# A change to a kernel

A Trainium2 kernel in raw Bass. Each change is traced through the code before it is run; then its result is given, and at the end why.

## The inputs

From the reference program:

~~~python
D_MODEL = 2048
BATCH = 1
SEQ = 256
DEPTH = 2
N_A_LAYERS = DEPTH // 2
N_B_LAYERS = DEPTH - N_A_LAYERS
RWKV_HEAD = 64
RWKV_HEADS = D_MODEL // RWKV_HEAD
D_DECAY_LORA = max(32, int(round(1.8 * D_MODEL ** 0.5 / 32)) * 32)
D_AAA_LORA = max(32, int(round(1.8 * D_MODEL ** 0.5 / 32)) * 32)
D_GATE_LORA = max(32, int(round(0.6 * D_MODEL ** 0.8 / 32)) * 32)
GN_EPS = 64e-5
MOBA_HEAD_DIM = 128
MOBA_HEADS = D_MODEL // MOBA_HEAD_DIM
MOBA_BLOCK = 256
MOBA_TOPK = 3
MOBA_Q_CHUNK = 32
NEG = -1e30
D_FF = ((8 * D_MODEL // 3 + 255) // 256) * 256
ALPHA = (2 * DEPTH) ** 0.25
BETA = (8 * DEPTH) ** -0.25
LN_EPS = 1e-5
kernel_name = "yoco_rwkv7_moba_deepnorm"
_drawn_inputs = setup_inputs
def setup_inputs(seed: int = 0) -> dict:
    key = jax.random.key(seed)
    ks = iter(jax.random.split(key, 40))
    f32 = jnp.float32
    D, F, H, N = D_MODEL, D_FF, RWKV_HEADS, RWKV_HEAD
    A, Bn = N_A_LAYERS, N_B_LAYERS
    HD = MOBA_HEADS * MOBA_HEAD_DIM
    def dense(shape, fan_in, scale=1.0):
        return jax.random.normal(next(ks), shape, f32) * (scale * fan_in ** -0.5)
    def noise(shape, s):
        return jax.random.normal(next(ks), shape, f32) * s
    ratio = jnp.arange(D, dtype=f32) / (D - 1)
    w0_base = -6.0 + 5.0 * ratio ** 0.85 + 0.5
    return {
        "x": jax.random.normal(next(ks), (BATCH, SEQ, D), f32),
        "a_mix": jax.random.uniform(next(ks), (A, 6, D), f32, 0.1, 0.9),
        "a_w_r": dense((A, D, D), D),
        "a_w_k": dense((A, D, D), D),
        "a_w_v": dense((A, D, D), D),
        "a_w_o": dense((A, D, D), D, BETA),
        "a_w0": w0_base[None, :] + noise((A, D), 0.1),
        "a_w1": dense((A, D, D_DECAY_LORA), D, 0.1),
        "a_w2": dense((A, D_DECAY_LORA, D), D_DECAY_LORA, 0.1),
        "a_a0": noise((A, D), 0.1),
        "a_a1": dense((A, D, D_AAA_LORA), D, 0.1),
        "a_a2": dense((A, D_AAA_LORA, D), D_AAA_LORA, 0.1),
        "a_g1": dense((A, D, D_GATE_LORA), D),
        "a_g2": dense((A, D_GATE_LORA, D), D_GATE_LORA),
        "a_k_k": 0.85 + noise((A, D), 0.02),
        "a_k_a": 1.0 + noise((A, D), 0.02),
        "a_r_k": -0.04 + noise((A, H, N), 0.02),
        "a_lnx_w": 1.0 + noise((A, D), 0.02),
        "a_lnx_b": noise((A, D), 0.02),
        "kv_w_k": dense((D, HD), D),
        "kv_w_v": dense((D, HD), D),
        "b_w_q": dense((Bn, D, HD), D),
        "b_w_o": dense((Bn, HD, D), HD, BETA),
        "ffn_w_gate": dense((DEPTH, D, F), D),
        "ffn_w_up": dense((DEPTH, D, F), D),
        "ffn_w_down": dense((DEPTH, F, D), F, BETA),
        "ln1_w": 1.0 + noise((DEPTH, D), 0.02),
        "ln1_b": noise((DEPTH, D), 0.02),
        "ln2_w": 1.0 + noise((DEPTH, D), 0.02),
        "ln2_b": noise((DEPTH, D), 0.02),
    }
def setup_inputs(seed=0):
    import zlib
    import numpy as np
    out = dict(_drawn_inputs(seed))
    spreads = {}
    factors = {'a_w1': 8.0,
     'a_w2': 8.0,
     'a_a0': 5.771,
     'a_a1': 8.0,
     'a_a2': 8.0,
     'a_k_k': 8.0,
     'a_k_a': 8.0,
     'a_r_k': 7.811,
     'a_lnx_w': 8.0,
     'a_lnx_b': 8.0}
    for name, (base, spread) in spreads.items():
        noise = np.random.default_rng([zlib.crc32(name.encode()), seed]).standard_normal(out[name].shape)
        drawn = base * np.exp(spread * noise) if base else spread * noise
        out[name] = __import__('jax').numpy.asarray(drawn.astype(out[name].dtype))
    for name, factor in factors.items():
        out[name] = (out[name] * factor).astype(out[name].dtype)
    return out
~~~

## The kernel

This version passes the check below. Parts that the changes do not touch are left out, as marked.

~~~python
from contextlib import ExitStack
import numpy as np
import concourse.bass as bass
from concourse import mybir
F32 = mybir.dt.float32
F32R = mybir.dt.float32r
ALU = mybir.AluOpType
ACT = mybir.ActivationFunctionType
AX = mybir.AxisListType
P = 128
D = 2048
T = 256
TT = T // P
KT = D // P
NB = 512
# ... lines 16 to 25 left out
HD = 64
CHUNK = 64
PAIRS = D // P
LEVELS = 6
HEADS = 16
DEPTH = 2
ALPHA = float((2 * DEPTH) ** 0.25)
LN_EPS = 1e-5
GN_EPS = 64e-5
# ... lines 35 to 42 stand in the diff
    s, t = i[:, None], i[None, :]
    same = s // CHUNK == t // CHUNK
# ... lines 45 to 51 stand in the diff
    for l in range(LEVELS):
        m = 2 ** l
        a, b = (s, t) if l else (t, s)
        c[:, C_LM + l * P:C_LM + (l + 1) * P] = (s == t) | ((a // (2 * m) == b // (2 * m)) & (a // m % 2 == 1) & (b // m % 2 == 0))
    c[:, C_BD:C_BD + P] = s // HD == t // HD
    cap = np.where(t <= s, 3e38, NEG / SCALE)
    c[:, C_CAP:C_CAP + P] = cap
    c[:, C_CAP + P:C_CAP + 2 * P] = 3e38
    c[:, C_CAP + 2 * P:C_CAP + 3 * P] = cap
# ... lines 61 to 70 left out
class Count:
# ... lines 72 to 78 left out
    def enter(self, i, per):
        self.start, self.per = self.n, per
        self.base = i * per + self.start
        self.n = 0
# ... lines 83 to 85 left out
def trunk(nc, x, rows, rwkv_rows, lora, w, consts, ln_rows, y):
    with ExitStack() as ctx:
# ... lines 88 to 102 left out
        gsm = sb("gsm", [P, 5, 8])
# ... lines 104 to 114 left out
        ps = ctx.enter_context(nc.psum_tensor("ps", [P, 8, NB], F32))
        def carve(base, at, *shape):
            n = int(np.prod(shape))
            v = base[:, at:at + n]
# ... lines 119 to 121 left out
            return v.rearrange(f"p ({' '.join(names)}) -> p {' '.join(names)}", **{q: n for q, n in zip(names[:-1], shape[:-1])})
        KB = 256
        K_ = carve(big, 0, TT, D)
        L_ = carve(big, 16 * KB, TT, D)
# ... lines 126 to 129 left out
        R_ = carve(big, 40 * KB, TT, D)
        V_ = carve(big, 56 * KB, TT, D)
# ... lines 132 to 139 left out
        g1 = carve(big, 40 * KB, KT, LG)
        w2 = carve(big, 0, D)
        a2 = carve(big, 8 * KB, D)
        g2 = carve(big, 88 * KB, 2, D)
        places = [[a2t, 0, 8192], [big, 104 * KB, 124 * KB], [big, 36 * KB, 40 * KB], [big, 32 * KB, 34 * KB]]
        def tmp(*shape):
            n = int(np.prod(shape))
# ... lines 147 to 153 stand in the diff
                self.bank = 4 * n
                self.G = tmp(2, 2, 4, P)
                self.Z, self.XT = tmp(4, P), tmp(4, P)
                self.Ls, self.Vs = tmp(TT, P), tmp(TT, P)
                self.bh, self.kh = tmp(TT, P), tmp(TT, P)
                self.arT = tmp(TT, 2, P)
                self.bkT = tmp(2, 2, TT, P)
                PP = tmp(3, TT, P)
# ... lines 162 to 174 stand in the diff
        bsum = sb("bsum", [P, TT, 2 * PAIRS])
        npar = [carve(big, (104 + 6 * n) * KB, 3, NB) for n in range(2)]
        ntmp = carve(big, 36 * KB, TT, NB)
        H = carve(common, 0, TT, D)
        Zn = carve(common, 16 * KB, TT, D)
        ltmp = carve(common, 32 * KB, 2, KC, T)
        gtmp = carve(common, 32 * KB, TT, NB)
# ... lines 182 to 203 left out
        names = ("ls_set cum_made decay_done rt_done tr_made arT_set bkT_set g_made g_raw g_set z_made z_set x_made x_set "
                 "xt_made xt_set av_made av_set uh_made u_set wt_made wt_set pu_made ps_made s_set y_made y_set")
        lq = [{n: sem(f"lane{s}_{n}") for n in names.split()} for s in range(2)]
        par_in, zz_done, zeros_set, idle_set, y_normed, pool_step = (sem(n) for n in ("par_in", "zz_done", "zeros_set", "idle_set", "y_normed", "pool_step"))
# ... lines 208 to 214 left out
        al = [{n: sem(f"heads{s}_{n}") for n in anames.split()} for s in range(2)]
# ... lines 216 to 218 left out
        def _(sp):
# ... lines 220 to 253 left out
            yv = y[0].rearrange("(t p) d -> p t d", p=P)
            for b in range(NJ):
                cs = slice(b * NB, (b + 1) * NB)
                sp.wait_ge(h_done, 3 * TT + b + 1)
                sp.dma_start(yv[:, :, cs], H[:, :, cs]).then_inc(y_out, 16)
            sp.wait_ge(y_out, 16 * NJ)
        @block.gpsimd
        def _(pool):
# ... lines 262 to 264 left out
            def wait_aside(k, ready, value):
                pool.wait_ge(ready, value)
                nc.gpsimd.tensor_tensor(idle[:, k:k + 1], idle[:, 0:1], idle[:, 0:1], ALU.mult)
            nc.gpsimd.dma_start(ident[:], consts[:, C_ID:C_ID + P]).then_inc(id_in, 16)
            for b in range(NJ):
                cs = slice(b * NB, (b + 1) * NB)
                nc.gpsimd.dma_start(xn[:, :, cs], xv[:, :, cs]).then_inc(x_in[b], 16)
# ... lines 272 to 280 left out
            pool.wait_ge(mix_done, 3 * (KT // KC))
            for n in range(NJ):
                if n >= 2:
                    pool.wait_ge(nk_done, n - 1)
                nc.gpsimd.dma_start(npar[n % 2], rwkv_rows[0:3, n * NB:(n + 1) * NB].partition_broadcast(P)).then_inc(npar_in[n % 2], 16)
            pool.wait_ge(chunk_used, 12 * CJ)
            nc.gpsimd.dma_start(a2t[:, 0:C_CAP - C_TI], consts[:, C_TI:C_CAP]).then_inc(masks_in, 16)
# ... lines 288 to 296 stand in the diff
                    pstep.up(ins)
                    wait_aside(k, pool_step, pstep.now())
                cs = bass.ds(i * (2 * P), 2 * P)
                yv, vv = R_[:, :, cs], V_[:, :, cs].rearrange("p t (h i) -> p t h i", i=HD)
                pool.wait_ge(lq[0]["y_set"], i + 1)
                wait_aside(1, lq[1]["y_set"], i + 1)
                nc.gpsimd.tensor_tensor(vv, vv, bsum[:, :, bass.ds(i * 4, 4)].unsqueeze(3).broadcast_to([P, TT, 4, HD]), ALU.mult)
                pool.wait_ge(par_in, i * 16 + 16)
                wait_aside(2, y_normed, i + 1)
                then(3, nc.gpsimd.tensor_tensor(yv, yv, par[:, 0].unsqueeze(1).broadcast_to([P, TT, 2 * P]), ALU.mult))
                then(4, nc.gpsimd.tensor_tensor(yv, yv, par[:, 1].unsqueeze(1).broadcast_to([P, TT, 2 * P]), ALU.add))
                nc.gpsimd.tensor_tensor(yv, yv, V_[:, :, cs], ALU.add).then_inc(zz_done, 1)
            def mask_products(i):
                for ln, q in zip(lanes, lq):
                    pool.wait_ge(q["g_raw"], i + 1)
                    for n, x in ((1, 0), (1, 1), (0, 1)):
                        m = ln.G[:, n, x]
                        last = nc.gpsimd.tensor_tensor(m, m, mask_ar[:, x * P:(x + 1) * P].unsqueeze(1).broadcast_to([P, 4, P]), ALU.mult)
# ... lines 315 to 317 left out
            with pool.Fori(0, PAIRS // 2 - 1) as i:
                pstep.enter(i, 2)
# ... lines 320 to 322 left out
                load_par(bass.ds(i * (2 * P) + 2 * P, 2 * P))
                pstep.leave(PAIRS // 2 - 1)
            for q in lq:
                pool.wait_ge(q["rt_done"], PAIRS // 2)
# ... lines 327 to 335 left out
            nc.gpsimd.dma_start(cap, consts[:, C_CAP:C_END]).then_inc(cap_in, 16)
            def stage(i, s, which):
                cs = bass.ds(i * (4 * P) + 2 * s * P, 2 * P)
                if which == "qk":
                    nc.gpsimd.tensor_copy(stg[s][:, 0], Qn[:, :, cs])
                    nc.gpsimd.tensor_copy(stg[s][:, 1], Kn[:, :, cs]).then_inc(al[s]["qk_staged"], 1)
                else:
                    nc.gpsimd.tensor_copy(stg[s][:, 2], Vn[:, :, cs]).then_inc(al[s]["v_staged"], 1)
# ... lines 344 to 356 left out
        def _(pe):
            mm, tr = nc.tensor.matmul, nc.tensor.transpose
# ... lines 359 to 410 left out
            for n, (m, buf) in enumerate(((w1, L_), (a1, A_))):
                mx = buf.rearrange("p t (k n) -> p (t k) n", n=T)
                for k in range(KT):
                    pe.wait_ge(lmix_done, n * KT + k + 1)
                    last = mm(ps[0:LR, 4 + n, 0:T], m[:, k, :], mx[:, k, :], start=(k == 0), stop=(k == KT - 1))
                last.then_inc(lora1_made, 1)
            pe.wait_ge(g1_in, 16)
            mx = L_.rearrange("p t (k n) -> p (t k) n", n=T)
            for k in range(KT):
                pe.wait_ge(lmix_done, 2 * KT + k + 1)
                for m in range(2):
                    last = mm(ps[:, 6 + m, 0:T], g1[:, k, m * P:(m + 1) * P], mx[:, k, :], start=(k == 0), stop=(k == KT - 1))
# ... lines 423 to 426 left out
            for n in range(2 * NJ):
# ... lines 428 to 430 left out
                for t in range(TT):
                    last = mm(ps[:, 4 + 2 * (n % 2) + t, :], h[0:LR + 1, t * P:(t + 1) * P],
# ... lines 433 to 437 left out
                job(c + CJ, j // 2, 1, KT, ahi, alo)
                jobs(c + 2 * CJ, j + 2, NJ - 2, KT, ahi, alo)
            for b in range(2):
                pe.wait_ge(bank_free[b], 7)
            def rows_of(c):
                return c // 2, slice((c % 2) * CHUNK, (c % 2 + 1) * CHUNK)
            def blocks(out, lhs, rhs, **kw):
# ... lines 445 to 463 stand in the diff
                        for n, src in enumerate((ln.at, ln.rt)):
                            tr(ps[:, b + 2, (t * 2 + n) * P:(t * 2 + n + 1) * P], src[:, t, :], ident[:])
                    for n, src in enumerate((ln.bh, ln.kh)):
                        for t in range(TT):
                            last = tr(ps[:, b + 3, (n * TT + t) * P:(n * TT + t + 1) * P], src[:, t, :], ident[:])
                    last.then_inc(q["tr_made"], 1)
                for ln, q, b in both:
                    pe.wait_ge(q["arT_set"], one)
                    pe.wait_ge(q["bkT_set"], one)
# ... lines 473 to 477 left out
                for l in range(1, LEVELS):
                    for ln, q, b in both:
                        pe.wait_ge(q["xt_set"], i * LEVELS + l)
                        if l == 1:
                            pe.wait_ge(q["g_raw"], one)
# ... lines 483 to 485 left out
                    if l == 4:
                        for ln, q, b in both:
                            pe.wait_ge(q["g_set"], one)
                            blocks(lambda j: ps[:, b + 2, j * HD:(j + 1) * HD], lambda j: ln.G[:, 1, 0, j, :], v_of(ln.Vs)).then_inc(q["av_made"], 1)
                    for ln, q, b in both:
                        pe.wait_ge(q["x_set"], i * (LEVELS - 1) + l)
                        blocks(lambda j: ps[:, b, j * P:(j + 1) * P], lambda j: ln.G[:, 0, 0, j, :], lambda j: ln.X[:, j, :]).then_inc(q["z_made"], 1)
                    for ln, q, b in both:
                        pe.wait_ge(q["z_set"], i * (LEVELS - 1) + l)
                        blocks(lambda j: ps[:, b + 3, j * P:(j + 1) * P], lambda j: ln.Z[:, j, :], lambda j: ln.XT[:, j, :]).then_inc(q["xt_made"], 1)
                for ln, q, b in both:
                    pe.wait_ge(q["xt_set"], one * LEVELS)
                    for t in range(TT):
                        for h in range(2):
                            last = mm(ps[h * HD:(h + 1) * HD, b + 1, t * P:(t + 1) * P], ln.at[:, t, h * HD:(h + 1) * HD],
                                      ln.XT[:, 2 * h + t, :], start=True, stop=True)
                    last.then_inc(q["wt_made"], 1)
                    pe.wait_ge(q["av_set"], one)
                    blocks(lambda j: v_of(ps[:, b + 2, T:2 * T].rearrange("p (t c) -> p t c", t=TT))(j), lambda j: ln.XT[:, j, :],
                           lambda j: ln.AV[:, j, :]).then_inc(q["uh_made"], 1)
                def y_part(ln, b, n, rhs, j, **kw):
                    t, hh = j % 2, slice((j // 2) * HD, (j // 2 + 1) * HD)
                    return mm(ps[:, b + 3, t * P + hh.start:t * P + hh.stop], ln.G[:, n, 1, j, :], rhs[:, t, hh], skip_group_check=True, **kw)
# ... lines 509 to 519 stand in the diff
                    for ln, q, b in both:
                        if c:
                            if c < 3:
                                mm(ps[:, b + 2, 0:P], ident[:], ln.S[:, c - 1, :], start=True, stop=False)
                                mm(ps[:, b + 2, 0:P], ln.kh[rc, t, :], ln.Vs[rc, t, :], start=False, stop=False)
                            mm(ps[rc, b + 3, t * P:(t + 1) * P], ln.arT[:, t, 1, rc], ln.S[:, c - 1, :],
                               start=False, stop=False, skip_group_check=True)
                    for ln, q, b in both:
                        pe.wait_ge(q["u_set"], i * 4 + (c + 1))
                        if c == 0:
                            mm(ps[:, b + 2, 0:P], ln.kh[rc, t, :], ln.Vs[rc, t, :], start=True, stop=False)
                        if c < 3:
                            mm(ps[:, b + 2, 0:P], ln.bh[rc, t, :], ln.U[rc, t, :], start=False, stop=True).then_inc(q["ps_made"], 1)
                    if c % 2:
                        for ln, q, b in both:
                            y_part(ln, b, 0, ln.U, t, start=False, stop=False)
# ... lines 536 to 544 stand in the diff
            for n in range(NJ):
                if n >= 2:
                    pe.wait_ge(gated, n - 1)
                for t in range(TT):
                    for k in range(2):
                        last = mm(ps[:, 4 + 2 * (n % 2) + t, :], hg[:, k, t * P:(t + 1) * P], g2[:, k, n * NB:(n + 1) * NB], start=(k == 0), stop=(k == 1))
                last.then_inc(gate_made, 1)
# ... lines 552 to 561 left out
            def ffn(layer):
# ... lines 563 to 571 left out
                with pe.Fori(0, FB - 1) as i:
# ... lines 573 to 585 left out
            with pe.Fori(0, HEADS // 4) as i:
                one = i + 1
                lane = [(al[s], 4 * s, stg[s], QKT[s], Sm[s], PT[s]) for s in range(2)]
                for q, b, st, qkt, sm, pt in lane:
                    pe.wait_ge(q["qk_staged"], one)
# ... lines 591 to 594 left out
                for q, b, st, qkt, sm, pt in lane:
                    pe.wait_ge(q["qkt_set"], one)
# ... lines 597 to 600 left out
                for q, b, st, qkt, sm, pt in lane:
                    pe.wait_ge(q["p_normed"], one)
# ... lines 603 to 606 left out
                for q, b, st, qkt, sm, pt in lane:
                    pe.wait_ge(q["pt_set"], one)
                    pe.wait_ge(q["v_staged"], one)
# ... lines 610 to 619 left out
        def _(act):
            A = nc.scalar.activation
            def split_hi(c, u, n):
                for ch in range(n):
# ... lines 624 to 627 left out
                    nc.scalar.copy(whi[:, s], raw[:, s]).then_inc(hi_done, 1)
            for g in range(KT // KC):
                act.wait_ge(xt_made, g + 1)
                nc.scalar.copy(xT[:, g * KC:(g + 1) * KC, 1:T + 1], ps[:, 4 + g % 4, :].rearrange("p (k t) -> p k t", k=KC)).then_inc(xt_copied, 1)
            act.wait_ge(rows_made, 2)
            nc.scalar.copy(mixT[:], ps[:, 0, 0:6 * KT]).then_inc(bank_free[0], 1)
            nc.scalar.copy(lnT[:], ps[:, 2, 0:P]).then_inc(bank_free[1], 1)
            split_hi(0, 0, RING)
            act.wait_ge(lora1_made, 1)
            A(hw[0:LR], ps[0:LR, 4, 0:T], ACT.Tanh).then_inc(lora1_copied, 1)
            act.wait_ge(lora1_made, 2)
            nc.scalar.copy(ha[0:LR], ps[0:LR, 5, 0:T]).then_inc(lora1_copied, 1)
            act.wait_ge(lora1_made, 3)
            for m in range(2):
                A(hg[:, m], ps[:, 6 + m, 0:T], ACT.Sigmoid).then_inc(lora1_copied, 1)
            for n in range(2 * NJ):
                act.wait_ge(lora2_made, n + 1)
                dst = (L_, A_)[n // NJ][:, :, (n % NJ) * NB:(n % NJ + 1) * NB]
                A(dst, ps[:, 4 + 2 * (n % 2):6 + 2 * (n % 2), :], ACT.Sigmoid).then_inc(lora2_copied, 1)
            def project(c0, n, dst, col=0):
                with act.Fori(0, n // 2) as i:
                    for b in range(2):
                        split_hi(i * (2 * CJ) + (c0 + b * CJ + RING), i * (2 * CJ // RING) + (c0 + b * CJ + RING) // RING, CJ)
                        act.wait_ge(chunk_used, i * (2 * CJ) + (c0 + (b + 1) * CJ))
                        nc.scalar.copy(dst[:, :, bass.ds(i * (2 * NB) + (col + b * NB), NB)], ps[:, 2 * b:2 * b + 2, :]).then_inc(bank_free[b], 1)
            def project_v(c0):
                for b in range(NJ):
# ... lines 655 to 657 left out
                    A(ntmp, KN_[:, :, b * NB:(b + 1) * NB], ACT.Square).then_inc(sq_done, 1)
                    split_hi(c + RING, c // RING + 1, RING)
                    act.wait_ge(chunk_used, c0 + (b + 1) * CJ)
                    nc.scalar.copy(V_[:, :, b * NB:(b + 1) * NB], ps[:, 2 * (b % 2):2 * (b % 2) + 2, :]).then_inc(bank_free[b % 2], 1)
            for n, dst in enumerate((K_, R_, V_)):
                for g in range(KT // KC):
                    act.wait_ge(mix_done, n * (KT // KC) + g + 1)
                    nc.scalar.copy(ahi[:, g * KC:(g + 1) * KC], mtmp[:, g % 2]).then_inc(mixhi_done, 1)
                if n < 2:
                    project(n * NJ * CJ, NJ, dst)
                else:
                    project_v(n * NJ * CJ)
# ... lines 670 to 690 stand in the diff
                    for h in range(2):
                        hh = slice(h * HD, (h + 1) * HD)
                        last = nc.scalar.copy(ln.bkT[hh, :, h], ps[hh, b + 3, :].rearrange("p (a t b) -> p a t b", a=2, t=TT))
                    last.then_inc(q["bkT_set"], 1)
                for ln, q, b in both:
                    act.wait_ge(q["g_made"], one * 2)
                    for n, x in ((0, 1), (1, 0), (1, 1)):
                        last = nc.scalar.copy(ln.G[:, n, x], ps[:, b + 2 * n + x, :].rearrange("p (j c) -> p j c", j=4))
                    last.then_inc(q["g_raw"], 1)
                for l in range(1, LEVELS):
                    if l == 4:
                        for ln, q, b in both:
                            act.wait_ge(q["av_made"], one)
                            nc.scalar.copy(ln.AV, ps[:, b + 2, 0:T].rearrange("p (a b) -> p a b", a=4)).then_inc(q["av_set"], 1)
# ... lines 705 to 720 stand in the diff
            def quiet_jobs(c0, n, kt, last=False):
                per = kt // KC
                rounds = n // 2 - (1 if last else 0)
                if rounds:
                    with act.Fori(0, rounds) as i:
                        split_hi(i * (2 * per) + (c0 + RING), i * (2 * per // RING) + (c0 + RING) // RING, 2 * per)
                if last:
                    c = c0 + rounds * 2 * per + RING
                    split_hi(c, c // RING, 2 * per - RING)
            def norm_affine(n):
                for g in range(KT // KC):
# ... lines 732 to 734 left out
                    for k2 in range(KC):
                        k = g * KC + k2
                        ins = A(ltmp[:, g % 2, k2], ps[:, 4 + g % 4, k2 * T:(k2 + 1) * T], ACT.Identity,
                                scale=lnT[:, (n * 2) * KT + k:(n * 2) * KT + k + 1],
                                bias=lnT[:, (n * 2 + 1) * KT + k:(n * 2 + 1) * KT + k + 1])
                    ins.then_inc(ln_aff, 1)
            def ffn(layer):
                c0, _ = PH[f"up{layer}"]
                u0 = layer * FB
                def hidden_hi(i, f0):
                    act.wait_ge(h_tr, i + 1)
                    A(hThi[:, f0, :], ps[:, 4:6, :].rearrange("p a (k t) -> p (a k) t", k=2), ACT.Copy).then_inc(hhi_done, 1)
                split_hi(c0 + RING, c0 // RING + 1, CJ)
                act.wait_ge(chunk_used, c0 + CJ)
                A(gtmp, ps[:, 0:2, :], ACT.Silu).then_inc(bank_free[0], 1)
                split_hi(c0 + RING + CJ, c0 // RING + 1 + CJ // RING, CJ)
                act.wait_ge(h_done, (1 if layer == 0 else 3) * TT)
                with act.Fori(0, FB - 1) as i:
# ... lines 753 to 757 left out
                    A(gtmp, ps[:, 0:2, :], ACT.Silu).then_inc(bank_free[0], 1)
# ... lines 759 to 767 left out
            for b in range(2):
# ... lines 769 to 772 left out
                nc.scalar.copy(Kn[:, :, b * NB:(b + 1) * NB], ps[:, 2 * b:2 * b + 2, :]).then_inc(bank_free[b], 1)
# ... lines 774 to 778 left out
            with act.Fori(0, HEADS // 4) as i:
                one = i + 1
                for s, q in enumerate(al):
                    act.wait_ge(q["nm_set"], one)
# ... lines 783 to 788 left out
                for s, q in enumerate(al):
                    act.wait_ge(q["pt_made"], one)
                    nc.scalar.copy(PT[s], ps[:, 4 * s:4 * s + 2, 0:3 * P]).then_inc(q["pt_set"], 1)
                for s, q in enumerate(al):
                    act.wait_ge(q["o_made"], one)
                    A(ahi[:, bass.ds(i * 4 + 2 * s, 2), :], ps[:, 4 * s + 2:4 * s + 4, 0:T], ACT.Copy).then_inc(q["ohi_set"], 1)
# ... lines 795 to 798 left out
        def _(dve):
            V = nc.vector
            step = Count(dve_step)
            def then(ins):
                step.up(ins)
                dve.wait_ge(dve_step, step.now())
            def rsqrt_seed(dst, src, t):
                I32 = mybir.dt.int32
                then(V.tensor_scalar(t.bitcast(I32), src.bitcast(I32), 1, None, ALU.logical_shift_right))
                then(V.tensor_scalar(dst.bitcast(I32), t.bitcast(I32), -1.0, float(0x5F3759DF), ALU.mult, ALU.add))
            def newton(dst, src, t):
                then(V.tensor_tensor(t, dst, dst, ALU.mult))
                then(V.scalar_tensor_tensor(out=t, in0=t, scalar=-0.5, in1=src, op0=ALU.mult, op1=ALU.mult))
                then(V.scalar_tensor_tensor(out=dst, in0=t, scalar=1.5, in1=dst, op0=ALU.add, op1=ALU.mult))
            def rsqrt(dst, src, t):
                rsqrt_seed(dst, src, t)
                for _ in range(3):
                    newton(dst, src, t)
            def split_lo(c, n, s0=0):
                for ch in range(n):
                    s = (s0 + ch) % RING
                    dve.wait_ge(hi_done, c + (ch + 1))
                    V.tensor_tensor(wlo[:, s], raw[:, s], whi[:, s].bitcast(F32), ALU.subtract).then_inc(split_done, 1)
# ... lines 822 to 824 left out
            for g in range(KT // KC):
                dve.wait_ge(xt_copied, g + 1)
                k = slice(g * KC, (g + 1) * KC)
                V.tensor_tensor(xxT[:, k], xT[:, k, 0:T], xT[:, k, 1:T + 1], ALU.subtract).then_inc(xx_done, 1)
# ... lines 829 to 852 left out
            def tail(n, g):
                dve.wait_ge(mixhi_done, n * (KT // KC) + g + 1)
                V.tensor_tensor(alo[:, g * KC:(g + 1) * KC], mtmp[:, g % 2], ahi[:, g * KC:(g + 1) * KC].bitcast(F32),
                                ALU.subtract).then_inc(act_ready, 1)
# ... lines 857 to 864 left out
            def normalise(n, part):
                cs = slice(n * NB, (n + 1) * NB)
# ... lines 867 to 875 left out
                if part == 0:
                    dve.wait_ge(npar_in[n % 2], 16 * (n // 2 + 1))
                    V.tensor_tensor(kn, k_, k_k, ALU.mult).then_inc(sq_asked, 1)
                elif part == 1:
                    dve.wait_ge(sq_done, n + 1)
                    for t in range(TT):
                        last = V.tensor_reduce(nr[0][:, 8 * t:8 * (t + 1)], ntmp[:, t].rearrange("p (h i) -> p h i", i=HD), AX.X, ALU.add)
                    then(last)
                    then(V.tensor_scalar(nr[0], nr[0], 1e-24, None, ALU.max))
                    rsqrt(nr[1], nr[0], nr[2])
                    then(V.scalar_tensor_tensor(out=ntmp, in0=b_, scalar=1.0, in1=k_a, op0=ALU.subtract, op1=ALU.mult))
                    then(V.scalar_tensor_tensor(out=k_, in0=ntmp, scalar=1.0, in1=k_, op0=ALU.add, op1=ALU.mult))
                elif part == 2:
                    then(by_head(kn, nr[1], ALU.mult))
                    V.tensor_tensor(b_, kn, b_, ALU.mult)
                    then(V.tensor_tensor(ntmp, k_, r_k, ALU.mult))
                else:
                    then(V.tensor_tensor(ntmp, ntmp, r_, ALU.mult))
                    for t in range(TT):
                        last = V.tensor_reduce(bsum[:, t, hs], ntmp[:, t].rearrange("p (h i) -> p h i", i=HD), AX.X, ALU.add)
# ... lines 896 to 899 left out
            for b in range(2):
                dve.wait_ge(bank_free[b], 5)
            for n in range(NJ):
                for part in range(4):
                    split_lo(2 * NJ * CJ + n * CJ + RING + 2 * part, 2, 2 * part % RING)
                    normalise(n, part)
            dve.wait_ge(masks_in, 16)
# ... lines 907 to 921 stand in the diff
                    dve.wait_ge(q["g_made"], i * 2 + 1)
                    A = ln.G[:, 0, 0]
                    then(V.tensor_tensor(A, ps[:, b, :].rearrange("p (j c) -> p j c", j=4), mask_ar[:, 0:P].unsqueeze(1).broadcast_to([P, 4, P]), ALU.mult))
                    then(V.tensor_tensor(A, A, ident[:].unsqueeze(1).broadcast_to([P, 4, P]), ALU.add))
                    V.tensor_tensor(ln.XT, A, level_mask(0), ALU.mult).then_inc(q["xt_set"], 1)
                def take_x(l):
                    for ln, q, b in both:
                        dve.wait_ge(q["x_made"], i * (LEVELS - 1) + l)
                        V.tensor_copy(ln.X, ps[:, b + 1, :].rearrange("p (a b) -> p a b", a=4)).then_inc(q["x_set"], 1)
                take_x(1)
                for l in range(1, LEVELS):
                    for ln, q, b in both:
                        dve.wait_ge(q["z_made"], i * (LEVELS - 1) + l)
# ... lines 935 to 940 stand in the diff
                for c in range(4):
                    t, rc = c // 2, slice((c % 2) * CHUNK, (c % 2 + 1) * CHUNK)
                    if c:
                        for ln, q, b in both:
                            dve.wait_ge(q["pu_made"], i * 3 + c)
                            V.tensor_tensor(ln.U[rc, t], ps[rc, b, 0:P], ln.U[rc, t], ALU.add).then_inc(q["u_set"], 1)
                    if c < 3:
                        for ln, q, b in both:
# ... lines 949 to 979 stand in the diff
                c = slice(n * NB, (n + 1) * NB)
                V.tensor_tensor(R_[:, :, c], R_[:, :, c], ps[:, 4 + 2 * (n % 2):6 + 2 * (n % 2), :], ALU.mult).then_inc(gated, 1)
            for g in range(KT // KC):
                dve.wait_ge(mixhi_done, 3 * (KT // KC) + g + 1)
                V.tensor_tensor(alo[:, g * KC:(g + 1) * KC], ps[:, 4 + g % 4, :].rearrange("p (k t) -> p k t", k=KC),
                                ahi[:, g * KC:(g + 1) * KC].bitcast(F32), ALU.subtract).then_inc(z_tr_done, 1)
            def residual(c0, kt, n, last=False):
                per = kt // KC
                for b in range(NJ):
                    left = per if not (last and b == NJ - 1) else per - RING
                    first = c0 + b * per + RING
                    for ch in range(left):
                        s = (first + ch) % RING
                        dve.wait_ge(hi_done, first + ch + 1)
                        V.tensor_tensor(wlo[:, s], raw[:, s], whi[:, s].bitcast(F32), ALU.subtract).then_inc(split_done, 1)
# ... lines 995 to 997 left out
                    cs = slice(b * NB, (b + 1) * NB)
                    V.scalar_tensor_tensor(out=Zn[:, :, cs], in0=H[:, :, cs], scalar=ALPHA, in1=ps[:, 2 * (b % 2):2 * (b % 2) + 2, :],
                                           op0=ALU.mult, op1=ALU.add).then_inc(bank_free[b % 2], 1)
                    dve.wait_ge(bank_free[b % 2], (c_jobs[n] + b) // 2 + 2)
                    for t in range(TT):
                        ins = V.bn_stats(stats[:, t, b, :], Zn[:, t, cs])
                then(ins)
                for t in range(TT):
                    then(V.bn_aggr(mv[:, t, :], stats[:, t]))
                then(V.tensor_scalar(var[:], mv[:, :, 1], LN_EPS, None, ALU.add))
                rsqrt(rstd[:], var[:], small[:, 8:8 + TT])
                for b in range(NJ):
                    cs = slice(b * NB, (b + 1) * NB)
# ... lines 1011 to 1014 left out
            def norm_split(n):
                for g in range(KT // KC):
# ... lines 1017 to 1019 left out
                    V.tensor_tensor(alo[:, k], ltmp[:, g % 2], ahi[:, k].bitcast(F32), ALU.subtract).then_inc(ln_hi, 1)
            def natural(n, t):
# ... lines 1022 to 1024 left out
                V.tensor_tensor(H[:, t], H[:, t], wb[:, 1], ALU.add).then_inc(h_done, 1)
# ... lines 1026 to 1030 left out
            def ffn(layer):
                c0, j0 = PH[f"up{layer}"]
                u0 = layer * FB
                def multiply(c_end, up_seen):
                    dve.wait_ge(bank_free[0], up_seen)
                    dve.wait_ge(chunk_used, c_end)
                    V.tensor_tensor(gtmp, gtmp, ps[:, 2:4, :], ALU.mult).then_inc(bank_free[1], 1)
                def hidden_lo(i, f0):
                    dve.wait_ge(hhi_done, i + 1)
                    V.tensor_tensor(hTlo[:, f0, :], ps[:, 4:6, :].rearrange("p a (k t) -> p (a k) t", k=2),
                                    hThi[:, f0, :].bitcast(F32), ALU.subtract).then_inc(hlo_done, 1)
# ... lines 1042 to 1062 left out
            with dve.Fori(0, HEADS // 4) as i:
                step.enter(i, 2 * 3)
                one = i + 1
                for s, q in enumerate(al):
                    dve.wait_ge(q["qk_tr"], one)
                    V.tensor_copy(QKT[s], ps[:, 4 * s:4 * s + 2, :]).then_inc(q["qkt_set"], 1)
                for s, q in enumerate(al):
                    sm, mx = Sm[s], asm[s][:, 0]
                    dve.wait_ge(q["s_made"], one)
# ... lines 1072 to 1074 left out
                    V.tensor_scalar(mx, mx, NEG / SCALE, -SCALE, ALU.max, ALU.mult).then_inc(q["nm_set"], 1)
                for s, q in enumerate(al):
                    sm, rs = Sm[s], asm[s][:, 2]
                    dve.wait_ge(q["p_set"], one)
                    then(V.reciprocal(rs, asm[s][:, 1]))
                    V.tensor_tensor(sm[:, :, 0:P], sm[:, :, 0:P], rs[:, 0].unsqueeze(2).broadcast_to([P, 2, P]), ALU.mult)
                    V.tensor_tensor(sm[:, :, P:3 * P], sm[:, :, P:3 * P], rs[:, 1].unsqueeze(2).broadcast_to([P, 2, 2 * P]),
                                    ALU.mult).then_inc(q["p_normed"], 1)
                for s, q in enumerate(al):
                    dve.wait_ge(q["ohi_set"], one)
                    hs = bass.ds(i * 4 + 2 * s, 2)
                    V.tensor_tensor(alo[:, hs, :], ps[:, 4 * s + 2:4 * s + 4, 0:T], ahi[:, hs, :].bitcast(F32), ALU.subtract).then_inc(q["olo_set"], 1)
# ... lines 1087 to 1092 left out
            for b in range(NJ):
                cs = slice(b * NB, (b + 1) * NB)
                dve.wait_ge(xhat_done, 3 * NJ + b + 1)
                then(V.tensor_tensor(H[:, :, cs], Zn[:, :, cs], bcast_row(wb[:, 0, cs]), ALU.mult))
                V.tensor_tensor(H[:, :, cs], H[:, :, cs], bcast_row(wb[:, 1, cs]), ALU.add).then_inc(h_done, 1)
# ... lines 1098 to 1116 left out
    ln = give("ln_rows", np.stack([np.stack([np.stack([i[f"ln{n}_w"][l], i[f"ln{n}_b"][l]]) for n in (1, 2)]) for l in range(DEPTH)]))
# ... lines 1118 to 1121 left out
~~~

## The check

Each version is built for the chip and then run in the instruction-level simulator with its race detector on. The run must end, and the outputs must be finite and agree with the reference within bounds. A version can fail by a data race, a semaphore race, a deadlock, NaN or inf, wrong values, a read of memory that it has not written, or a refusal by the build. The simulator fills memory that was never written with NaN and refuses most reads of bytes that still belong to an earlier tile. The race detector takes semaphore waits and drains, with what follows from them, as order. Queue order serves between TensorE's matmuls and transposes, except in the row-tile case below; on another engine it does not order a compute instruction's write after an earlier compute instruction's read, whatever the distance. It also counts as data races, when nothing orders them, two engines on one PSUM bank and 32-partition quadrant, reads included; two matmuls from different row tiles of one tiling mode into one bank and quadrant; and two Pool instructions in which different Q7 cores both read or both write the same 16 partitions, the cores being counted from each operand's start partition. A wait on an engine's compute instruction covers its earlier compute instructions. Most reads of SBUF or PSUM bytes last written under another tensor's name are refused, padding included.

## Change 1, to the kernel above

~~~diff
--- before.py
+++ after.py
@@ -35,8 +35,8 @@
 NEG = -1e30
 SCALE = float(P) ** -0.5
 DECAY = float(np.exp(-0.5))
-C_ID, C_TI, C_TE, C_IND, C_AR, C_LM, C_BD, C_CAP = np.cumsum(
-    [0, P, P, P, 2, 2 * P, LEVELS * P, P]).tolist()
+C_ID, C_TI, C_IND, C_AR, C_LM, C_BD, C_CAP = np.cumsum(
+    [0, P, P, 2, 2 * P, LEVELS * P, P]).tolist()
 C_END = C_CAP + 3 * P
 def constants():
     i = np.arange(P)
@@ -45,7 +45,6 @@
     c = np.zeros((P, C_END), np.float32)
     c[:, C_ID:C_ID + P] = s == t
     c[:, C_TI:C_TI + P] = np.where(same & (s <= t), -DECAY, 0)
-    c[:, C_TE:C_TE + P] = np.where(same & (s < t), -DECAY, 0)
     c[:, C_IND:C_IND + 2] = np.where(s // CHUNK == np.arange(2)[None, :], -DECAY, 0)
     c[:, C_AR:C_AR + P] = same & (s < t)
     c[:, C_AR + P:C_AR + 2 * P] = same & (s <= t)
@@ -147,7 +146,7 @@
             place = next(p for p in places if p[1] + n <= p[2])
             place[1] += n
             return carve(place[0], place[1] - n, *shape)
-        tri_i, tri_e, ind = tmp(P), tmp(P), tmp(2)
+        tri_i, ind = tmp(P), tmp(2)
         mask_ar, mask_lv, mask_bd = tmp(2 * P), tmp(LEVELS, P), tmp(P)
         class Lane:
             def __init__(self, n):
@@ -162,13 +161,14 @@
                 self.Pi, self.Pn, self.Pe = (PP[:, n] for n in range(3))
                 self.at, self.rt = self.Pe, self.Pi
                 self.X = PP[:, 0:2].rearrange("p n t c -> p (n t) c")
-                self.AV = self.Ls.rearrange("p t (b c) -> p (t b) c", c=CHUNK)
-                self.U = self.Pi
-                self.WT = self.Pn
+                over = [self.G[:, 1, 0, 2 * k:2 * k + 2, :] for k in range(2)]
+                self.AV = over[0].rearrange("p t (b c) -> p (t b) c", c=CHUNK)
+                self.U = over[1]
+                self.WT = self.G[:, 0, 0, 0:2, :]
                 self.S = self.Z
         lanes = [Lane(0), Lane(1)]
         for ln in lanes:
-            ln.PC = tmp(4)
+            ln.PC, ln.PCn = tmp(4), tmp(4)
         par = tmp(2, 2 * P)
         y_sq = lanes[0].G[:, 0, 0].rearrange("p j c -> p (j c)").rearrange("p (t c) -> p t c", t=TT)
         KN_ = carve(big, 88 * KB, TT, D)
@@ -288,9 +288,9 @@
             def load_par(cs):
                 nc.gpsimd.dma_start(par, rwkv_rows[3:5, cs].partition_broadcast(P)).then_inc(par_in, 16)
             pool.wait_ge(nk_done, NJ)
-            load_par(slice(0, 2 * P))
             for s in range(2):
                 nc.gpsimd.memset(lanes[s].bkT, 0.0).then_inc(zeros_set, 1)
+            load_par(slice(0, 2 * P))
             pstep = Count(pool_step)
             def finish(i):
                 def then(k, ins):
@@ -445,19 +445,18 @@
                 for j in range(4):
                     last = mm(out(j), lhs(j), rhs(j), start=True, stop=True)
                 return last
-            def recur(i):
+            def decays(i):
+                for ln, q in zip(lanes, lq):
+                    pe.wait_ge(q["ls_set"], i + 1)
+                    mm(ps[:, ln.bank + 1, 0:T], tri_i, ln.Ls.rearrange("p t c -> p (t c)"), start=True, stop=True)
+                    for t in range(TT):
+                        last = mm(ps[:, ln.bank + 1, T + 2 * t:T + 2 * t + 2], ln.Ls[:, t, :], ind, start=True, stop=True)
+                    last.then_inc(q["cum_made"], 1)
+            def recur(i, more):
                 one = i + 1
                 both = [(lanes[s], lq[s], lanes[s].bank) for s in range(2)]
                 def v_of(m):
                     return lambda j: m[:, j % 2, (j // 2) * HD:(j // 2 + 1) * HD]
-                for ln, q, b in both:
-                    pe.wait_ge(q["ls_set"], one)
-                    flat = ln.Ls.rearrange("p t c -> p (t c)")
-                    mm(ps[:, b, 0:T], tri_i, flat, start=True, stop=True)
-                    mm(ps[:, b, T:2 * T], tri_e, flat, start=True, stop=True)
-                    for t in range(TT):
-                        last = mm(ps[:, b + 1, 2 * t:2 * t + 2], ln.Ls[:, t, :], ind, start=True, stop=True)
-                    last.then_inc(q["cum_made"], 1)
                 for ln, q, b in both:
                     pe.wait_ge(q["rt_done"], one)
                     for t in range(TT):
@@ -509,11 +508,14 @@
                 for ln, q, b in both:
                     for j in range(4):
                         y_part(ln, b, 1, ln.Vs, j, start=(j == 0), stop=False)
+                for ln, q, b in both:
+                    pe.wait_ge(q["wt_set"], one)
+                if more:
+                    decays(i + 1)
                 for c in range(4):
                     t, rc = rows_of(c)
                     for ln, q, b in both:
                         if c == 0:
-                            pe.wait_ge(q["wt_set"], one)
                             continue
                         pe.wait_ge(q["s_set"], i * 3 + c)
                         mm(ps[rc, b, 0:P], ln.WT[:, t, rc], ln.S[:, c - 1, :], start=True, stop=True).then_inc(q["pu_made"], 1)
@@ -536,9 +538,13 @@
                             last = y_part(ln, b, 0, ln.U, 2 + t, start=False, stop=(c == 3))
                             if c == 3:
                                 last.then_inc(q["y_made"], 1)
+                for q in lq:
+                    pe.wait_ge(q["y_set"], one)
             pe.wait_ge(masks_in, 16)
-            with pe.Fori(0, PAIRS // 2) as i:
-                recur(i)
+            decays(0)
+            with pe.Fori(0, PAIRS // 2 - 1) as i:
+                recur(i, True)
+            recur(PAIRS // 2 - 1, False)
             pe.wait_ge(g2_in, 16)
             for s in range(2):
                 pe.wait_ge(lq[s]["y_set"], PAIRS // 2)
@@ -670,21 +676,22 @@
             act.wait_ge(bank_free[0], 7)
             act.wait_ge(bank_free[1], 7)
             act.wait_ge(nk_done, NJ)
-            def recur(i):
+            def take_logs(i):
+                for s, (ln, q) in enumerate(zip(lanes, lq)):
+                    nc.scalar.copy(ln.Ls, L_[:, :, bass.ds(i * (2 * P) + s * P, P)]).then_inc(q["ls_set"], 1)
+            def decays(i):
+                for ln, q in zip(lanes, lq):
+                    act.wait_ge(q["cum_made"], i + 1)
+                    ci = ps[:, ln.bank + 1, 0:T].rearrange("p (t c) -> p t c", t=TT)
+                    A(ln.Pi, ci, ACT.Exp)
+                    A(ln.Pn, ci, ACT.Exp, scale=-1.0)
+                    A(ln.Pe, ln.Ls, ACT.Exp, scale=DECAY)
+                    A(ln.PCn, ps[:, ln.bank + 1, T:T + 4], ACT.Exp).then_inc(q["decay_done"], 1)
+            def recur(i, more):
                 one = i + 1
                 both = [(lanes[s], lq[s], lanes[s].bank) for s in range(2)]
                 for s, (ln, q, b) in enumerate(both):
-                    cs = bass.ds(i * (2 * P) + s * P, P)
-                    nc.scalar.copy(ln.Ls, L_[:, :, cs]).then_inc(q["ls_set"], 1)
-                for s, (ln, q, b) in enumerate(both):
                     nc.scalar.copy(ln.Vs, V_[:, :, bass.ds(i * (2 * P) + s * P, P)])
-                for ln, q, b in both:
-                    act.wait_ge(q["cum_made"], one)
-                    ci = ps[:, b, 0:T].rearrange("p (t c) -> p t c", t=TT)
-                    A(ln.Pi, ci, ACT.Exp)
-                    A(ln.Pn, ci, ACT.Exp, scale=-1.0)
-                    A(ln.Pe, ps[:, b, T:2 * T].rearrange("p (t c) -> p t c", t=TT), ACT.Exp)
-                    A(ln.PC, ps[:, b + 1, 0:4], ACT.Exp).then_inc(q["decay_done"], 1)
                 for ln, q, b in both:
                     act.wait_ge(q["tr_made"], one)
                     nc.scalar.copy(ln.arT, ps[:, b + 2, :].rearrange("p (t a b) -> p t a b", t=TT, a=2)).then_inc(q["arT_set"], 1)
@@ -705,16 +712,23 @@
                     for ln, q, b in both:
                         act.wait_ge(q["xt_made"], i * (LEVELS - 1) + l)
                         nc.scalar.copy(ln.XT, ps[:, b + 3, :].rearrange("p (a b) -> p a b", a=4)).then_inc(q["xt_set"], 1)
+                if more:
+                    take_logs(i + 1)
                 for ln, q, b in both:
                     act.wait_ge(q["wt_made"], one)
                     nc.scalar.copy(ln.WT, ps[:, b + 1, 0:T].rearrange("p (t b) -> p t b", t=TT)).then_inc(q["wt_set"], 1)
+                if more:
+                    decays(i + 1)
                 for s, (ln, q, b) in enumerate(both):
                     act.wait_ge(q["y_made"], one)
                     nc.scalar.copy(R_[:, :, bass.ds(i * (2 * P) + s * P, P)],
                                    ps[:, b + 3, 0:T].rearrange("p (t b) -> p t b", t=TT)).then_inc(q["y_set"], 1)
             act.wait_ge(zeros_set, 2)
-            with act.Fori(0, PAIRS // 2) as i:
-                recur(i)
+            take_logs(0)
+            decays(0)
+            with act.Fori(0, PAIRS // 2 - 1) as i:
+                recur(i, True)
+            recur(PAIRS // 2 - 1, False)
             for g in range(KT // KC):
                 act.wait_ge(z_tr, g + 1)
                 nc.scalar.copy(ahi[:, g * KC:(g + 1) * KC], ps[:, 4 + g % 4, :].rearrange("p (k t) -> p k t", k=KC)).then_inc(mixhi_done, 1)
@@ -907,15 +921,17 @@
             def recur(i):
                 one = i + 1
                 both = [(lanes[s], lq[s], lanes[s].bank) for s in range(2)]
-                if not isinstance(i, int):
-                    group_norm(i - 1)
                 for s, (ln, q, b) in enumerate(both):
                     cs = bass.ds(i * (2 * P) + s * P, P)
                     dve.wait_ge(q["decay_done"], one)
-                    V.scalar_tensor_tensor(out=ln.at, in0=KN_[:, :, cs], scalar=-1.0, in1=ln.Pe, op0=ALU.mult, op1=ALU.mult)
+                    V.tensor_copy(ln.PC, ln.PCn)
+                    then(V.scalar_tensor_tensor(out=ln.at, in0=KN_[:, :, cs], scalar=-1.0, in1=ln.Pe, op0=ALU.mult, op1=ALU.mult))
+                    V.tensor_tensor(ln.at, ln.at, ln.Pi, ALU.mult)
                     V.tensor_tensor(ln.bh, A_[:, :, cs], ln.Pn, ALU.mult)
                     V.tensor_tensor(ln.kh, K_[:, :, cs], ln.Pn, ALU.mult)
                     V.tensor_tensor(ln.rt, R_[:, :, cs], ln.Pi, ALU.mult).then_inc(q["rt_done"], 1)
+                if not isinstance(i, int):
+                    group_norm(i - 1, 0)
                 def level_mask(l):
                     return mask_lv[:, l].unsqueeze(1).broadcast_to([P, 4, P])
                 for ln, q, b in both:
@@ -935,6 +951,8 @@
                         V.tensor_tensor(ln.Z, ps[:, b, :].rearrange("p (a b) -> p a b", a=4), level_mask(l), ALU.mult).then_inc(q["z_set"], 1)
                     if l < LEVELS - 1:
                         take_x(l + 1)
+                    if 0 < l < 4 and not isinstance(i, int):
+                        group_norm(i - 1, l)
                 for ln, q, b in both:
                     dve.wait_ge(q["uh_made"], one)
                     V.tensor_copy(ln.U, ps[:, b + 2, T:2 * T].rearrange("p (t b) -> p t b", t=TT)).then_inc(q["u_set"], 1)
@@ -949,31 +967,39 @@
                             dve.wait_ge(q["ps_made"], i * 3 + (c + 1))
                             V.scalar_tensor_tensor(out=ln.S[:, c], in0=ps[:, b + 2, 0:P], scalar=ln.PC[:, c:c + 1], in1=mask_bd, op0=ALU.mult,
                                                    op1=ALU.mult).then_inc(q["s_set"], 1)
-            def group_norm(i):
+            def group_norm(i, part):
                 cs = bass.ds(i * (2 * P), 2 * P)
                 yv = R_[:, :, cs]
                 def heads(v):
                     return v.rearrange("p t (h i) -> p t h i", i=HD)
                 def per_head(v):
                     return v.rearrange("p (t h) -> p t h", t=TT).unsqueeze(3).broadcast_to([P, TT, 4, HD])
-                for q in lq:
-                    dve.wait_ge(q["y_set"], i + 1)
-                then(V.tensor_reduce(gsm[:, 0].rearrange("p (t h) -> p t h", t=TT), heads(yv), AX.X, ALU.add))
-                then(V.tensor_scalar(gsm[:, 1], gsm[:, 0], 1.0 / HD, None, ALU.mult))
-                then(V.tensor_tensor(heads(yv), heads(yv), per_head(gsm[:, 1]), ALU.subtract))
-                then(V.tensor_tensor(y_sq, yv, yv, ALU.mult))
-                then(V.tensor_reduce(gsm[:, 0].rearrange("p (t h) -> p t h", t=TT), heads(y_sq), AX.X, ALU.add))
-                then(V.tensor_scalar(gsm[:, 2], gsm[:, 0], 1.0 / HD, GN_EPS, ALU.mult, ALU.add))
-                rsqrt(gsm[:, 3], gsm[:, 2], gsm[:, 4])
-                V.tensor_tensor(heads(yv), heads(yv), per_head(gsm[:, 3]), ALU.mult).then_inc(y_normed, 1)
+                if part == 0:
+                    for q in lq:
+                        dve.wait_ge(q["y_set"], i + 1)
+                    then(V.tensor_reduce(gsm[:, 0].rearrange("p (t h) -> p t h", t=TT), heads(yv), AX.X, ALU.add))
+                    then(V.tensor_scalar(gsm[:, 1], gsm[:, 0], 1.0 / HD, None, ALU.mult))
+                    then(V.tensor_tensor(heads(yv), heads(yv), per_head(gsm[:, 1]), ALU.subtract))
+                    then(V.tensor_tensor(y_sq, yv, yv, ALU.mult))
+                    then(V.tensor_reduce(gsm[:, 0].rearrange("p (t h) -> p t h", t=TT), heads(y_sq), AX.X, ALU.add))
+                    then(V.tensor_scalar(gsm[:, 2], gsm[:, 0], 1.0 / HD, GN_EPS, ALU.mult, ALU.add))
+                elif part == 1:
+                    rsqrt_seed(gsm[:, 3], gsm[:, 2], gsm[:, 4])
+                    newton(gsm[:, 3], gsm[:, 2], gsm[:, 4])
+                elif part == 2:
+                    newton(gsm[:, 3], gsm[:, 2], gsm[:, 4])
+                    newton(gsm[:, 3], gsm[:, 2], gsm[:, 4])
+                else:
+                    V.tensor_tensor(heads(yv), heads(yv), per_head(gsm[:, 3]), ALU.mult).then_inc(y_normed, 1)
             dve.wait_ge(bank_free[0], 7)
             dve.wait_ge(bank_free[1], 7)
             recur(0)
             with dve.Fori(0, PAIRS // 2 - 1) as i:
-                step.enter(i, 2 * 2 + 6 + 11)
+                step.enter(i, 2 + 2 * 2 + 6 + 11)
                 recur(i + 1)
                 step.leave(PAIRS // 2 - 1)
-            group_norm(PAIRS // 2 - 1)
+            for part in range(4):
+                group_norm(PAIRS // 2 - 1, part)
             dve.wait_ge(zz_done, PAIRS // 2)
             for n in range(NJ):
                 dve.wait_ge(gate_made, n + 1)
~~~

### Trace

1. Hunks in order.
- Constants: C_TE goes; the offsets after C_TI drop by 128.
- Buffers: `tri_e` goes. AV and U move to `G[:,1,0]` (j 0:2 and 2:4), WT moves to `G[:,0,0,0:2]`, and `PCn` is new.
- Pool: `load_par` moves after the bkT memsets.
- PE: `decays(i)` writes bank b+1, columns 0:260, and is issued for i+1 after wt_set(i). New y_set waits close each trip. The last trip is peeled.
- ACT: `take_logs` and `decays` are split out and run one trip ahead. Pe becomes exp(DECAY*Ls).
- DVE: PCn is copied to PC. `at` is built in two steps, the second multiplying by Pi. `group_norm` is split into parts 0..3. The step count gains 2.

2. Do the masks still line up? tri_i 128 + ind 2 + mask_ar 256 + mask_lv 768 + mask_bd 128 = 1282. C_CAP - C_TI = 128+2+256+768+128 = 1282. First-fit puts all five at the front of a2t, where the DMA `a2t[:, 0:C_CAP - C_TI]` lands. Space shrinks by 128 and grows by 8 floats.

3. Is the algebra right? The inclusive sum is -DECAY*sum(s<=t), and the exclusive sum is that plus DECAY*L_t. So exp(incl)*exp(DECAY*L) is the old Pe, and at = -KN*Pe*Pi matches.

4. The new aliases in G. AV overwrites G[1,0,0:2]: ACT waits av_made, which PE raises after its four reads of `ln.G[:, 1, 0, j, :]`, themselves after g_set. U overwrites G[1,0,2:4] after uh_made, which PE raises after waiting av_set. WT overwrites G[0,0,0:2] after wt_made, which follows every z matmul on PE. On the next trip ACT refills G[1,0] after g_made, behind PE's U reads in TensorE order. Those hold.

5. Can y_sq (lane 0's whole G[0,0]) destroy a live WT? In trip i, DVE writes y_sq for i-1 after y_set(i). That follows y_made of trip i-1, which PE raised after the last WT read, at c=3. Within trip i the A write comes after the reduce of y_sq, which has a `then`. WT of trip i is written only after the level loop. No overlap in time remains.

6. PSUM bank b+1. For trip i=0: DVE's last read is take_x(5), giving x_set 5; PE then writes W there, ACT copies it (wt_set 1), and PE waits wt_set 1 on both lanes before decays(1). ACT reads after cum_made 2. The next writer of b+1 is the G product of trip 1, after rt_done 2, which DVE raises after decay_done 2. During c=0..3 PE and DVE use b, b+2 and b+3 only. Ordered.

7. ACT writes Pi, Pn and Pe for i+1 after cum_made(i+1). PE reads of X (Pi and Pn) and of `ln.at` (Pe) precede decays(i+1) on PE, and U and WT no longer live there. Ls is rewritten after the last xt_made of the trip, long after cum_made(i). ACT's own earlier read of Ls is followed by decay_done, rt_done, and tr_made, which ACT waits on.

8. Can the lookahead deadlock? ACT issues ls_set(i+1) before waiting wt_made(i); PE raises wt_made before waiting ls_set(i+1). ACT then waits cum_made(i+1), which PE issues before y_made(i). PE's closing y_set wait needs only ACT's copy after y_made. For trips 0, a middle one and 6 this progresses. Trip 7 has `more` False, and totals reach 8. y_normed now arrives at l=3, after take_x(4), while PE needs g_set only at l=4. The line order of x_made and of Pool's loop body is partly left out, but neither printed wait forms a cycle.

9. The DVE step count. There is one `then` per lane for `at` (2), two per lane for A (4), 6 in part 0, and 2+3+6=11 in parts 1 and 2. This equals `2 + 2 * 2 + 6 + 11` = 23.

10. PC is a new write on DVE: `V.tensor_copy(ln.PC, ln.PCn)` in trip i+1 against reads by the S instructions of trip i. The S read at c=2 raises s_set i*3+3; PE waits it before pu_made i*3+3, and DVE waits that before U at c=3. So the copy is ordered. ACT rewrites PCn only after later waits that trail rt_done.

11. The new reader of Pi on DVE. The sequence for lane 0, trip 0:
- `then(V.scalar_tensor_tensor(out=ln.at, ...))` writes Pe and waits dve_step.
- `V.tensor_tensor(ln.at, ln.at, ln.Pi, ALU.mult)` reads Pi.
- bh reads Pn.
- kh reads Pn.
- `V.tensor_tensor(ln.rt, R_[:, :, cs], ln.Pi, ALU.mult)` writes `ln.rt`.
Is rt another buffer? `self.at, self.rt = self.Pe, self.Pi`: rt is Pi, the same 2x128 floats. The at multiply reads bytes which the rt multiply overwrites three instructions later.

12. Is there an order between them? The `then` stands before the read, not after it. The at multiply carries no increment; bh and kh have neither wait nor increment, and rt's `.then_inc(q["rt_done"], 1)` fires after the write. No drain is present. The check states that outside TensorE queue order does not order a write after an earlier read, whatever the distance. The old code had only the rt instruction itself reading Pi, so no earlier reader existed. The Trainium skill's VectorE page says its DRAIN is a start-to-start gap and not a data-visibility fence, so it gives no order here. The pair is therefore unordered on every trip and lane, first at trip 0.

13. Remaining places. The at multiply reading the first at write is covered by `then`. PE's transposes of at are covered by rt_done. Pool's `load_par` move changes only issue order, with `par_in` counts unchanged. The new SBUF operands are same-size views, and the Pi, Pn and PCn activations read fp32 PSUM on ACT (Pe's reads Ls), which is legal.

14. Weighing. The lookahead, the bank reuse and the G aliases all close. The one fault is the write of rt over Pi after the unwaited read by the second at multiply. It needs no special timing, since the detector looks for order and none exists. Values would likely come out right in queue order, so the race report is the expected first failure.

Verdict before the run: it fails with a data race (chance of passing: 4 in 100).

### Result

The version passed the check.

## Why change 1 passed

A near version failed with a data race:

~~~text
PsumBankConflict: PSUM bank conflict (core 0): PE WRITE(ps) and the earlier Activation READ(ps) both use PSUM bank 3, partitions 0-31, and nothing orders them: the earlier instruction is Activation instruction #211 and engine PE is only synchronized with Activation instructions through #206.
Prior Instruction I-8254 : ACT TensorCopy out=[dt.float32@big_set:R[Activation_tmp_8259][[31744, 128], [2048, 2], [1, 128]]] in=[dt.float32@ps_set+1536:[[4096, 128], [1, 256]]]  update:S[lane0_y_set]++1
[cut]
~~~

From that version to this one:

~~~diff
--- before.py
+++ after.py
@@ -539,4 +539,6 @@
                             if c == 3:
                                 last.then_inc(q["y_made"], 1)
+                for q in lq:
+                    pe.wait_ge(q["y_set"], one)
             pe.wait_ge(masks_in, 16)
             decays(0)
~~~

The change removes what ordered ACT's last read of a lane's bank b+3 before PE's next-trip transposes into it. Earlier, `ls_set` for a trip was raised after the previous trip's `y_set` copy, and DVE's `group_norm(i - 1)` waited for `y_set` before `rt_done`. Now `take_logs(i + 1)` and `decays(i + 1)` run before that copy, and `group_norm(i - 1, 0)` comes after `rt_done`. So `pe.wait_ge(q["rt_done"], one)` no longer implies the copy is finished.

The closing line is `pe.wait_ge(q["y_set"], one)`, for both lanes, at the end of PE's `recur`. The near version differs only by its absence. Its message names the ACT read at `ps_set+1536` (bank 3) updating `lane0_y_set`, instruction #211, with PE synchronized only through #206. Counting back over lane 1's four activations in `decays`, #206 is likely lane 0's `PCn` activation, reached through `decay_done` and `rt_done`. The PE write is likely a lane 0 `tr(ps[:, b+3, ...])`.

The message applies the rule of one bank and quadrant with no order; the Trainium skill's PSUM page calls such an overlap a hardware error. Whether they would overlap on a chip was not run.

The trace in hindsight. Step 14 went wrong; step 11 only named the buffers and the order of the instructions, and it holds. Step 14 took the unwaited read of Pi in `V.tensor_tensor(ln.at, ln.at, ln.Pi, ALU.mult)`, followed by the write through `ln.rt`, as a certain report. The pair and the lack of a wait between them are as printed, and the check's wording would flag them, yet the run did not. Nothing printed explains this. The rt instruction also reads the bytes it overwrites, and whether that matters to the detector is not shown. The Trainium skill calls VectorE strict FIFO, and bh and kh stand between; that makes harm unlikely, but the simulator pass settles nothing about the chip. Step 14's "expected first failure", and the 4 in 100 that followed, were too strong.

No step traced bank b+3. Step 6 covered b+1, and step 8 treated the new y_set wait only as a possible deadlock. Listing the waits lost when `ls_set` and `group_norm` moved would have shown why PE needs it.

To carry over. When work is issued a trip ahead, list every order that the moved signal used to imply, and check each PSUM bank's last reader against the next trip's first writer. Hold a same-engine write after an unwaited read as a possible report, not a certain one, when the writer also reads those bytes.
